# A change to a kernel

A Trainium2 kernel in raw Bass. Each change is traced through the code before it is run; then its result is given, and at the end why.

## The inputs

From the reference program:

~~~python
D_MODEL = 2048
BATCH = 1
SEQ = 512
DEPTH = 1
N_MIXERS = 2
NSA_HEADS = 16
NSA_GROUPS = 4
NSA_HEAD_DIM = 128
NSA_REP = NSA_HEADS // NSA_GROUPS
CMP_LEN = 32
CMP_STRIDE = 16
SEL_BLOCK = 64
N_SELECT = 16
WINDOW = 512
Q_BLOCK = 128
NSA_IN = NSA_HEADS * NSA_HEAD_DIM + 6 * NSA_GROUPS * NSA_HEAD_DIM + 3 * NSA_HEADS
ML_HEADS = 8
ML_V_DIM = D_MODEL // ML_HEADS
ML_QK_DIM = ML_V_DIM // 2
ML_CHUNK = 64
ML_IN = 2 * ML_HEADS * ML_QK_DIM + 2 * ML_HEADS * ML_V_DIM + 2 * ML_HEADS
D_FF = -(-8 * D_MODEL // (3 * 256)) * 256
EPS = 1e-6
NEG_INIT = -1e30
kernel_name = 'hybrid_nsa_mlstm_swiglu_trunk'
_drawn_inputs = setup_inputs
def setup_inputs(seed: int = 0) -> dict:
    key = jax.random.key(seed)
    ks = jax.random.split(key, 24)
    n_nsa = sum(1 for i in range(DEPTH) if i % N_MIXERS == 0)
    n_ml = sum(1 for i in range(DEPTH) if i % N_MIXERS == 1)
    dh = NSA_HEAD_DIM
    f32 = jnp.float32
    def nrm(k, shape, scale):
        return jax.random.normal(k, shape, f32) * scale
    f_bias = jnp.linspace(3.0, 6.0, ML_HEADS, dtype=f32)
    b_if = jnp.concatenate([nrm(ks[14], (n_ml, ML_HEADS), 0.1),
                            f_bias[None, :] + nrm(ks[15], (n_ml, ML_HEADS), 0.1)], axis=-1)
    return {
        'x': nrm(ks[0], (BATCH, SEQ, D_MODEL), 1.0),
        'norm_mix_g': 1.0 + nrm(ks[1], (DEPTH, D_MODEL), 0.02),
        'norm_ffn_g': 1.0 + nrm(ks[2], (DEPTH, D_MODEL), 0.02),
        'nsa_w_in': nrm(ks[3], (n_nsa, D_MODEL, NSA_IN), D_MODEL ** -0.5),
        'nsa_b_gate': nrm(ks[4], (n_nsa, 3 * NSA_HEADS), 0.1),
        'nsa_q_norm_g': 1.0 + nrm(ks[5], (n_nsa, dh), 0.02),
        'nsa_k_norm_g': 1.0 + nrm(ks[6], (n_nsa, 3, dh), 0.02),
        'nsa_cmp_pos': nrm(ks[7], (n_nsa, 2, CMP_LEN, dh), 0.1),
        'nsa_cmp_w1': nrm(ks[8], (n_nsa, 2, CMP_LEN * dh, dh), (CMP_LEN * dh) ** -0.5),
        'nsa_cmp_b1': nrm(ks[9], (n_nsa, 2, dh), 0.02),
        'nsa_cmp_w2': nrm(ks[10], (n_nsa, 2, dh, dh), dh ** -0.5),
        'nsa_w_out': nrm(ks[11], (n_nsa, NSA_HEADS * dh, D_MODEL), (NSA_HEADS * dh) ** -0.5),
        'ml_w_in': nrm(ks[12], (n_ml, D_MODEL, ML_IN), D_MODEL ** -0.5),
        'ml_b_if': b_if,
        'ml_out_norm_g': 1.0 + nrm(ks[13], (n_ml, ML_HEADS * ML_V_DIM), 0.02),
        'ml_w_out': nrm(ks[16], (n_ml, ML_HEADS * ML_V_DIM, D_MODEL), (ML_HEADS * ML_V_DIM) ** -0.5),
        'ffn_w_gate': nrm(ks[17], (DEPTH, D_MODEL, D_FF), D_MODEL ** -0.5),
        'ffn_w_up': nrm(ks[18], (DEPTH, D_MODEL, D_FF), D_MODEL ** -0.5),
        'ffn_w_down': nrm(ks[19], (DEPTH, D_FF, D_MODEL), D_FF ** -0.5),
    }
def setup_inputs(seed=0):
    import zlib
    import numpy as np
    out = dict(_drawn_inputs(seed))
    spreads = {}
    factors = {'norm_mix_g': 8.0,
     'norm_ffn_g': 3.832,
     'nsa_b_gate': 7.011,
     'nsa_q_norm_g': 8.0,
     'nsa_k_norm_g': 8.0,
     'nsa_cmp_b1': 8.0}
    for name, (base, spread) in spreads.items():
        noise = np.random.default_rng([zlib.crc32(name.encode()), seed]).standard_normal(out[name].shape)
        drawn = base * np.exp(spread * noise) if base else spread * noise
        out[name] = __import__('jax').numpy.asarray(drawn.astype(out[name].dtype))
    for name, factor in factors.items():
        out[name] = (out[name] * factor).astype(out[name].dtype)
    return out
~~~

## The kernel

This version passes the check below. Parts that the changes do not touch are left out, as marked.

~~~python
import concourse.bass as bass
from concourse import mybir
from contextlib import ExitStack
P = 128
S, D = 512, 2048
HEADS, GROUPS, DH = 16, 4, 128
REP = HEADS // GROUPS
CMP_LEN, CMP_STRIDE = 32, 16
N_CMP = (S - CMP_LEN) // CMP_STRIDE + 1
CPAD = 32
SEL_BLOCK, N_SELECT, WINDOW = 64, 16, 512
D_FF = 5632
EPS = 1e-6
MASKED = -2.0 ** 100
FLOOR = -2.0 ** 66
TT = S // P
# ... lines 17 to 41 left out
OWN = LAST * REP
STEPS = REP * 2 * TT
# ... lines 44 to 51 left out
KSUM_AT, KB_AT, KB2_AT, QSUM_AT, KSPLIT_AT = 13, 17, 19, 26, STEPS - 2
assert S // SEL_BLOCK <= N_SELECT and WINDOW >= S
assert sum(FILL_P, HEAD_FILL) + TAIL_P == list(range(2 * P_UNITS)) and len(FILL_P) == STEPS
assert sum(FILL_A, HEAD_FILL) + TAIL_A + [END_A] == list(range(48)) and len(FILL_A) == STEPS
def nsa_swiglu_block(nc, x, mix_g, ffn_g, w_in, b_gate, q_g, k_g, cmp_pos, cmp_w1, cmp_b1, cmp_w2,
                     w_out, w_gate, w_up, w_down, out):
    f32, f32r, bf16 = mybir.dt.float32, mybir.dt.float32r, mybir.dt.bfloat16
    ACT, ALU, AX = mybir.ActivationFunctionType, mybir.AluOpType, mybir.AxisListType
    NC4 = N_CMP * GROUPS
    ctx = ExitStack()
    with ctx:
        def sb(name, shape, dt=f32):
            return ctx.enter_context(nc.sbuf_tensor(name, shape, dt))
        def over(name, shape, at, dt=f32):
            return nc.alloc_sbuf_tensor_at(name, shape, dt, offset=at)
        def sem(name):
            return ctx.enter_context(nc.semaphore(name))
        hTh, hTl = sb("hTh", [P, KD, S], f32r), sb("hTl", [P, KD, S], f32r)
        raw = sb("raw", [P, RAW, UNIT])
        wh, wl = sb("wh", [P, RING, UNIT], f32r), sb("wl", [P, RING, UNIT], f32r)
        x_rows = sb("x_rows", [P, TT, D])
        ot = x_rows[:, :, :].rearrange("p t d -> p (t d)").rearrange("p (h s) -> p h s", s=S)
        x2 = x_rows
        q_at = nc.sbuf_base
        qh, ql = sb("qh", [P, REP, S], f32r), sb("ql", [P, REP, S], f32r)
        kh, kl = sb("kh", [P, 2, S], f32r), sb("kl", [P, 2, S], f32r)
        vh, vl = sb("vh", [P, TT, 2 * DH], f32r), sb("vl", [P, TT, 2 * DH], f32r)
        CB = [P, CMP_STRIDE, S // CMP_STRIDE + 2, GROUPS]
# ... lines 80 to 86 left out
        kst, vst = sb("kst", [P, 2, S]), sb("vst", [P, 2, S])
        gain_row = over("gain_row", [P, D], stage_at)
        ffn_work = over("ffn_work", [P, 4, S], stage_at)
        pbuf = sb("pbuf", [P, 2, S])
        PT_AT = [0, 3, 6, 4]
        pt_at = nc.sbuf_base
        pth, ptl = sb("pth", [P, 10, P], f32r), sb("ptl", [P, 10, P], f32r)
        w2 = over("w2", [P, 2, DH], pt_at)
        hdn = over("hdn", [P, N_CMP, GROUPS], pt_at + 1024)
        hdn3 = over("hdn3", [P, GROUPS, 3, CPAD], pt_at + 1536)
        rows = over("rows", [P, P], pt_at + 3072)
# ... lines 98 to 107 stand in the diff
        bgate = sb("bgate", [P, NG])
        gates = sb("gates", [P, TT, NG])
        gates_g = sb("gates_g", [P, TT, 3 * REP])
        hb = sb("hb", [P, 2])
        kch, kcl = sb("kch", [P, GROUPS, CPAD], f32r), sb("kcl", [P, GROUPS, CPAD], f32r)
        kcg = sb("kcg", [P, 2, CPAD], f32r)
        pc3 = sb("pc3", [P, TT, 3, CPAD])
# ... lines 115 to 125 stand in the diff
        rows_loaded, gain_loaded, gain2_loaded = sem("rows_loaded"), sem("gain_loaded"), sem("gain2_loaded")
        w2_loaded, bgate_loaded = sem("w2_loaded"), sem("bgate_loaded")
        x_loaded = [sem(f"x_loaded{t}") for t in range(TT)]
# ... lines 129 to 135 stand in the diff
        rowsT_done, cols_ready, pos_hi, pos_lo = sem("rowsT_done"), sem("cols_ready"), sem("pos_hi"), sem("pos_lo")
        gateT_copied, gates_done = sem("gateT_copied"), sem("gates_done")
        gate_arg, gate_exp, gates_ready = sem("gate_arg"), sem("gate_exp"), sem("gates_ready")
        c_hi, c_lo, hb_ready, gelu_done = sem("c_hi"), sem("c_lo"), sem("hb_ready"), sem("gelu_done")
        kc_done, kc_sq, kc_raw, kcsum_done, kc_den = (sem(n) for n in ("kc_done", "kc_sq", "kc_raw", "kcsum_done", "kc_den"))
        kc_root, kc_diag, kcb_done, kc_norm = sem("kc_root"), sem("kc_diag"), sem("kcb_done"), sem("kc_norm")
        kc_hi, kc_lo, vc_done, vc_hi, vc_ready = (sem(n) for n in ("kc_hi", "kc_lo", "vc_done", "vc_hi", "vc_ready"))
        vst_ready, ksq_ready, kst_ready, ksum_done = sem("vst_ready"), sem("ksq_ready"), sem("kst_ready"), sem("ksum_done")
        k_den, k_root, kdiag_ready, kb_done, k_norm = (sem(n) for n in ("k_den", "k_root", "kdiag_ready", "kb_done", "k_norm"))
        q_hi, q_lo, qsq_ready, qsum_done = sem("q_hi"), sem("q_lo"), sem("qsq_ready"), sem("qsum_done")
        q_den, rqn_ready, k_hi, k_lo, v_hi, v_lo = (sem(n) for n in ("q_den", "rqn_ready", "k_hi", "k_lo", "v_hi", "v_lo"))
        group_ready, cs_done, cs_ready, c_exp, pc_ready = (sem(n) for n in ("group_ready", "cs_done", "cs_ready", "c_exp", "pc_ready"))
        trc_done, ptc_hi, ptc_ready = sem("trc_done"), sem("ptc_hi"), sem("ptc_ready")
        s_done, nb_ready, exp_done, p_ready = sem("s_done"), sem("nb_ready"), sem("exp_done"), sem("p_ready")
        tr_done, pt_hi, pt_lo, pv_done, o_ready = (sem(n) for n in ("tr_done", "pt_hi", "pt_lo", "pv_done", "o_ready"))
        ot_hi, ot_lo, own_hi, own_lo = sem("ot_hi"), sem("ot_lo"), sem("own_hi"), sem("own_lo")
        x2a_added, x2b_added, x2_sq = sem("x2a_added"), sem("x2b_added"), sem("x2_sq")
        h2_ready, h2T_banks, h2T_hi, h2T_lo = sem("h2_ready"), sem("h2T_banks"), sem("h2T_hi"), sem("h2T_lo")
        r2_den, r2_root, r2_diag, rb_done = sem("r2_den"), sem("r2_root"), sem("r2_diag"), sem("rb_done")
        gs_ready, silu_done, m_ready, m_hi, m_lo = (sem(n) for n in ("gs_ready", "silu_done", "m_ready", "m_hi", "m_lo"))
        down_loaded = [sem(f"down_loaded{i}") for i in range(4)]
        t3_loaded, t3_summed, t1_summed = sem("t3_loaded"), sem("t3_summed"), sem("t1_summed")
        sums_ready, m_sums = sem("sums_ready"), sem("m_sums")
        y_added, stored = sem("y_added"), sem("stored")
# ... lines 160 to 166 left out
        def wait(eng, s, base, per=0, i=0):
            eng.wait_ge(s, i * per + base if per else base)
        def ended(halves):
            return [w // 2 for w in halves if w % 2]
        class Own:
            def __init__(self, eng):
                self.eng, self.base, self.local, self.per, self.i = eng, 0, 0, 0, 0
            def done(self, ins):
                ins.then_inc(vector_done, 1)
                self.local += 1
            def settle(self):
                wait(self.eng, vector_done, self.base + self.local, self.per, self.i)
            def enter(self, i, per):
                self.base += self.local
                self.local, self.per, self.i = 0, per, i
            def leave(self, turns):
                assert self.local == self.per, (self.local, self.per)
                self.base += turns * self.per
# ... lines 185 to 188 left out
        def pt_tiles(i, pt):
            t, bk = i % TT, bank(4 + i % 2)
            if t < TT - 1:
                return [(pt[:, t:t + 3 * t + 1:3, :], bk[:, 0:(t + 1) * P].rearrange("p (k c) -> p k c", c=P))]
            return [(pt[:, t:t + 7:3, :], bk[:, 0:t * P].rearrange("p (k c) -> p k c", c=P)),
                    (pt[:, PT_AT[t] + t, :], bk[:, t * P:(t + 1) * P])]
# ... lines 195 to 202 left out
        def _(sp):
# ... lines 204 to 253 left out
            def down_block(r, s, i, quad):
                dst, done = (t3[:, :], t3_loaded) if r == W12_COPY else (down[:, r, :], down_loaded[r])
                r = 1 if r == W12_COPY else r
                c, col = r // 2, quad * 1024 + r % 2 * 512
                for b in range(2):
                    src = w_down_v[c][:, bass.ds(i * 2 + s, 1), b, col:col + 512].rearrange("p s n -> p (s n)")
                    sp.dma_start(dst[:, b * 512:(b + 1) * 512], src).then_inc(done, 16)
# ... lines 261 to 286 left out
            for quad in range(2):
                for done, row, half in ((2, 0, 0), (5, 2, 1), (6, 0, 1), (7, 2, 0)):
                    at = (slice(None), slice(row, row + 2), slice(quad * 1024 + half * 512, quad * 1024 + half * 512 + 512))
                    sp.wait_ge(y_added, (SLABS - 1) * DOWN + quad * QUAD + done)
# ... lines 291 to 293 left out
        def _(pool):
# ... lines 295 to 298 left out
            pool.memset(ident[:, :], 0.0).then_inc(zeroed, 1)
            pool.memset(causal[:, :], 0.0).then_inc(zeroed, 1)
            pool.memset(causal_cmp[:, :, :], 0.0).then_inc(zeroed, 1)
            pool.memset(inv128[:, :], 1.0 / P).then_inc(zeroed, 1)
            pool.memset(neg_half[:, :], -0.5).then_inc(zeroed, 1)
            pool.memset(kch[:, :, :].bitcast(f32), 0.0).then_inc(zeroed, 1)
            pool.memset(kcl[:, :, :].bitcast(f32), 0.0).then_inc(zeroed, 1)
            pool.memset(hdn3[:, :, :, N_CMP:], 0.0).then_inc(zeroed, 1)
# ... lines 307 to 313 stand in the diff
                               channel_multiplier=1).then_inc(consts_ready, 1)
            pool.dma_start(bgate[:, :], b_gate.to_broadcast([P, NG])).then_inc(bgate_loaded, 16)
            pool.dma_start(w2[:, :, :], cmp_w2[0].rearrange("t p d -> p t d")).then_inc(w2_loaded, 16)
            def inverse_root(ap, done):
                n, m = ap.shape
                pool.tensor_tensor(ap, ap, neg_half[0:n, 0:1].to_broadcast([n, m]), ALU.pow).then_inc(done, 1)
            for t in range(TT):
                pool.wait_ge(rms_den, t + 1)
# ... lines 322 to 324 left out
            def group_roots(p):
                wait(pool, k_den, 1, 1, p)
                inverse_root(krr[:, :], k_root)
                for b in range(2):
                    wait(pool, q_den, b + 1, 2, p)
                    inverse_root(rqn[:, b * 2 * TT:(b + 1) * 2 * TT], rqn_ready)
# ... lines 331 to 340 left out
            for turn in range(2 * SLABS):
                pool.wait_ge(down_loaded[0], 32 * (turn + 1))
                pool.wait_ge(down_loaded[1], 32 * (turn + 1))
                pool.dma_start(down[:, 1, :], down[:, 0, :], accum_op=ALU.add).then_inc(t1_summed, 16)
                pool.wait_ge(down_loaded[3], 32 * (turn + 1))
                pool.wait_ge(t3_loaded, 32 * (turn + 1))
                pool.dma_start(t3[:, :], down[:, 3, :], accum_op=ALU.add).then_inc(t3_summed, 16)
        @block.scalar
        def _(act):
# ... lines 350 to 381 left out
            for ty in range(2):
                for j in range(CMP_UNITS):
# ... lines 384 to 389 left out
                    if n == CMP_UNITS + 8:
                        act.wait_ge(units_used, n + 1)
                        copy(pbuf[:, 0, :], bank(5)).then_inc(gateT_copied, 1)
                    split(n + RING)
                    if n == CMP_UNITS:
                        act.wait_ge(kc_done, 1)
                        square(sq[:, 0, 0:NC4], bank(6)[:, 0:NC4]).then_inc(kc_sq, 1)
                    if n == CMP_UNITS + 7:
                        act.wait_ge(kc_norm, 1)
                        copy(kch[:, :, 0:N_CMP], sq[:, 0, 0:NC4].rearrange("p (c g) -> p g c", g=GROUPS))\
                            .then_inc(kc_hi, 1)
                    if j == CMP_UNITS - 1:
# ... lines 402 to 408 left out
                        for dst in dsts:
                            last = nc.scalar.activation(dst, src, ACT.Gelu_apprx_tanh, bias=hb[:, ty:ty + 1])
# ... lines 411 to 415 left out
            def keys_out(per, i, p):
                wait(act, units_used, P0 + 8, per, i)
                for b in range(2):
                    square(sq[:, b, :], bank(proj_bank(p, 1) + b)).then_inc(ksq_ready, 1)
            def queries_out(per, i, p, h0):
# ... lines 421 to 425 left out
                for h in (h0, h0 + 1):
                    src = bank(proj_bank(p, 2 + h0 // 2) + h - h0)
                    copy(qh[:, h, :], src).then_inc(q_hi, 1)
                    square(sq[:, h - h0, :], src).then_inc(qsq_ready, 1)
            def keys_split(p):
                wait(act, k_norm, 2, 2, p)
                copy(kh[:, :, :], kst[:, :, :]).then_inc(k_hi, 1)
# ... lines 433 to 436 left out
            for u in range(P_UNITS):
# ... lines 438 to 449 left out
                if u == 2:
                    act.wait_ge(gate_arg, 1)
                    nc.scalar.activation(gates[:, :, :], gates[:, :, :], ACT.Exp, scale=-1.0).then_inc(gate_exp, 1)
                if u == 12:
                    keys_split(0)
            values_split(0)
            def attention(g, fill, tail, last):
                def compressed_exp():
# ... lines 458 to 468 stand in the diff
                    if i >= TT and i % TT == 0:
                        wait(act, pv_done, i // TT, 2 * REP, g)
                    for dst, src in pt_tiles(i, pth):
                        last = copy(dst, src)
                    last.then_inc(pt_hi, 1)
                def head_out(h):
                    wait(act, pv_done, 2 * (h + 1), 2 * REP, g)
                    if last:
                        copy(hTh[:, OWN + h, :], bank(1)).then_inc(own_hi, 1)
                    else:
                        copy(ot[:, bass.ds(g * REP + h, 1), :].rearrange("p a b -> p (a b)"), bank(1))\
# ... lines 480 to 482 left out
                def after(j):
                    ends = () if last else (V_AT, K_AT, Q_AT)
                    return ([] if j in ends else ended(fill[j])) + (ended(fill[j - 1]) if j - 1 in ends else [])
# ... lines 486 to 500 left out
                for i in range(1, STEPS + 1):
                    if i < STEPS:
# ... lines 503 to 506 left out
                    if j % 8 == 0 and j < STEPS:
                        wait(act, trc_done, j // 8 + 1, REP, g)
# ... lines 509 to 519 left out
                    if not last:
                        if j == KSPLIT_AT:
                            wait(act, s_done, STEPS, STEPS, g)
# ... lines 523 to 525 left out
                head_out(REP - 1)
# ... lines 527 to 536 left out
            for c in range(4):
# ... lines 538 to 541 left out
                for t in range(TT):
# ... lines 543 to 545 left out
                    nc.scalar.activation(pbuf[:, 0, :], x2[:, t, c * 512:(c + 1) * 512], ACT.Square,
# ... lines 547 to 552 left out
            def down_split(n, s, i, j):
# ... lines 554 to 558 left out
                elif o in (3, 4):
                    src, done = ((down[:, 1, :], t1_summed), (t3[:, :], t3_summed))[o - 3]
                    wait(act, done, 16 * (turn + 1), 64, i)
                else:
                    src, done = (down[:, 0, :], T2_DONE) if o == 2 else (down[:, 2, :], T4_DONE)
                    wait(act, sums_ready, 2 * turn + done, 8, i)
# ... lines 565 to 591 left out
            slab(MIXED, DOWNS[:RING], F0 + G_UNITS + (SLABS - 2) * TURN, SLABS - 1, 0)
            slab(DOWNS, [], F0 + G_UNITS + (SLABS - 1) * TURN, SLABS, 0)
        @block.vector
        def _(dve):
            own = Own(dve)
            def lo(dst, src, hi, done):
                nc.vector.tensor_tensor(dst, src, hi.bitcast(f32), ALU.subtract).then_inc(done, 1)
# ... lines 599 to 606 stand in the diff
                    .then_inc(rms_den, 1)
                if t == 0:
                    dve.wait_ge(gain_loaded, 16)
                dve.wait_ge(rms_root, t + 1)
                nc.vector.scalar_tensor_tensor(out=x_rows[:, t, :], in0=x_rows[:, t, :], scalar=rr[:, t:t + 1],
                                               in1=gain_row[:, :], op0=ALU.mult, op1=ALU.mult).then_inc(h_ready, 1)
            def hidden_columns(t):
# ... lines 614 to 629 left out
            for ty in range(2):
                for j in range(CMP_UNITS):
                    n = ty * CMP_UNITS + j
                    if n == 4:
# ... lines 634 to 636 left out
                        own.done(nc.vector.tensor_scalar(gains[:, :], cols[:, 67:70], cols[:, 66:67], None, ALU.mult))
                    if j == 4:
                        dve.wait_ge(units_used, n)
                        for part, at in ((0, 0), (1, S // CMP_STRIDE + 1)):
# ... lines 641 to 652 left out
                    if n == CMP_UNITS:
                        dve.wait_ge(kc_sq, 1)
                        nc.vector.tensor_scalar(sq[:, 1, 0:NC4], bank(6)[:, 0:NC4], gains[:, 0:1], None, ALU.mult)\
                            .then_inc(kc_raw, 1)
                    if n == CMP_UNITS + 2:
                        dve.wait_ge(kcsum_done, 1)
                        nc.vector.tensor_scalar(krr[0:NC4, 0:1], bank(7)[0:NC4, 0:1], EPS, P ** -2.0, ALU.add, ALU.mult)\
                            .then_inc(kc_den, 1)
                    if n == CMP_UNITS + 4:
                        dve.wait_ge(kc_root, 1)
                        nc.vector.tensor_scalar(sq[0:NC4, 0, 0:NC4], ident[0:NC4, 0:NC4], krr[0:NC4, 0:1], None, ALU.mult)\
                            .then_inc(kc_diag, 1)
                    if n == CMP_UNITS + 6:
                        dve.wait_ge(kcb_done, 1)
                        dve.wait_ge(kc_raw, 1)
                        nc.vector.tensor_tensor(sq[:, 0, 0:NC4], sq[:, 1, 0:NC4], bank(7)[:, 0:NC4], ALU.mult)\
                            .then_inc(kc_norm, 1)
                    if n == CMP_UNITS + 8:
                        dve.wait_ge(kc_hi, 1)
                        lo(kcl[:, :, 0:N_CMP], sq[:, 0, 0:NC4].rearrange("p (c g) -> p g c", g=GROUPS),
                           kch[:, :, 0:N_CMP], kc_lo)
                    if j == CMP_UNITS - 1:
                        dve.wait_ge(units_used, n + 1)
                        own.done(nc.vector.tensor_tensor(hb[:, ty:ty + 1], bank(4)[:, 0:1], cols[:, 64 + ty:65 + ty],
                                                         ALU.add))
                        own.settle()
                        nc.vector.tensor_tensor(hb[:, ty:ty + 1], bank(4)[:, S // 4:S // 4 + 1], hb[:, ty:ty + 1],
                                                ALU.add).then_inc(hb_ready, 1)
# ... lines 681 to 694 left out
            def keys_norm(p, b):
                wait(dve, kst_ready, 2, 2, p)
                wait(dve, kb_done, b + 1, 2, p)
                nc.vector.tensor_tensor(kst[:, b, :], kst[:, b, :], bank(0), ALU.mult).then_inc(k_norm, 1)
# ... lines 699 to 714 left out
            for u in range(P_UNITS):
# ... lines 716 to 735 left out
                if u == 2:
                    dve.wait_ge(gates_done, 1)
                    dve.wait_ge(bgate_loaded, 16)
                    nc.vector.tensor_tensor(gates[:, :, :], bank(4).rearrange("p (t c) -> p t c", t=TT)[:, :, P - NG:P],
                                            bgate[:, :].rearrange("p (a c) -> p a c", a=1).to_broadcast([P, TT, NG]),
                                            ALU.add).then_inc(gate_arg, 1)
                if u == 3:
                    dve.wait_ge(gate_exp, 1)
                    own.done(nc.vector.tensor_scalar_add(gates[:, :, :], gates[:, :, :], 1.0))
                    own.settle()
# ... lines 746 to 751 left out
            def attention(g, fill, tail, last):
                own.done(nc.vector.tensor_copy(kcg[:, 0, :], kch[:, bass.ds(g, 1), :].bitcast(f32)
                                               .rearrange("p a c -> p (a c)")))
                own.done(nc.vector.tensor_copy(kcg[:, 1, :], kcl[:, bass.ds(g, 1), :].bitcast(f32)
                                               .rearrange("p a c -> p (a c)")))
                own.done(nc.vector.tensor_copy(gates_g[:, :, :], gates[:, :, bass.ds(g * (3 * REP), 3 * REP)]))
# ... lines 758 to 764 left out
                def after(j):
                    ends = () if last else (V_AT, K_AT, Q_AT)
                    return ([] if j in ends else ended(fill[j])) + (ended(fill[j - 1]) if j - 1 in ends else [])
                def splits(units):
                    for u in units:
                        if last and u % 3 == 2:
# ... lines 771 to 773 left out
                            for b in range(2):
                                at = x2[:, 2 * b:2 * b + 2, u // 3 * 256:(u // 3 + 1) * 256]
                                nc.vector.tensor_tensor(at, at, bank(6 + b).rearrange("p (t c) -> p t c", t=2),
                                                        ALU.add).then_inc(x2a_added, 1)
                        if last:
                            split(A0 + u + RING)
                        else:
                            split(P0 + P_UNITS + u + RING, P_UNITS, g)
                if last:
# ... lines 783 to 790 stand in the diff
                    sc = ps[:, 0:2, :].rearrange("p b (i n c) -> p (b i) n c", n=2, c=CPAD)
                    wait(dve, cs_done, 1, 1, g)
                    for h in range(REP):
                        at = slice(h * TT, (h + 1) * TT)
                        last_ = nc.vector.tensor_tensor(pc[:, at, :], sc[:, at, 1, :], causal_cmp[:, :, :], ALU.add)
                    own.done(last_)
                    own.settle()
                    own.done(nc.vector.tensor_tensor(pc[:, :, :], pc[:, :, :], sc[:, :, 0, :], ALU.add))
                    own.settle()
                    own.done(nc.vector.reduce_max(cmx[:, :], pc[:, :, :], axis=AX.X))
                    own.settle()
                    own.done(nc.vector.tensor_scalar_max(cmx[:, :], cmx[:, :], FLOOR))
                    own.settle()
                    own.done(nc.vector.tensor_tensor(pc[:, :, :], pc[:, :, :], each(cmx[:, :]), ALU.subtract))
                    own.settle()
                    nc.vector.tensor_tensor(pc[:, :, :], pc[:, :, :], each(rqs[:, :]), ALU.mult).then_inc(cs_ready, 1)
                def compressed_thrice(h):
                    if h:
                        wait(dve, trc_done, h, REP, g)
                    at = slice(h * TT, (h + 1) * TT)
                    nc.vector.tensor_tensor(
                        pc3[:, :, :, :], pc[:, at, :].rearrange("p t (a c) -> p t a c", a=1).to_broadcast([P, TT, 3, CPAD]),
                        csum[:, at].rearrange("p (t a b) -> p t a b", a=1, b=1).to_broadcast([P, TT, 3, CPAD]),
                        ALU.mult).then_inc(pc_ready, 1)
                def compressed_weigh():
                    wait(dve, c_exp, 1, 1, g)
                    own.done(nc.vector.reduce_sum(csum[:, :], pc[:, :, :], axis=AX.X))
                    own.settle()
                    own.done(nc.vector.tensor_scalar_max(csum[:, :], csum[:, :], 1e-30))
                    own.settle()
                    own.done(nc.vector.reciprocal(csum[:, :], csum[:, :]))
                    own.settle()
                    gate3 = gates_g[:, :, :].rearrange("p t (h b) -> p h t b", b=3)
                    own.done(nc.vector.tensor_tensor(csum[:, :].rearrange("p (h t) -> p h t", h=REP),
                                                     csum[:, :].rearrange("p (h t) -> p h t", h=REP),
                                                     gate3[:, :, :, 0], ALU.mult))
                    own.settle()
                    compressed_thrice(0)
# ... lines 829 to 838 stand in the diff
                    wait(dve, exp_done, i + 1, STEPS, g)
                    own.done(nc.vector.tensor_scalar_max(wgt[:, e], sums[:, e], 1e-30))
                    own.settle()
# ... lines 842 to 847 stand in the diff
                    wait(dve, pt_hi, i + 1, STEPS, g)
                    for (dst, src), (hi, _) in zip(pt_tiles(i, ptl), pt_tiles(i, pth)):
                        last_ = nc.vector.tensor_tensor(dst, src, hi.bitcast(f32), ALU.subtract)
                    last_.then_inc(pt_lo, 1)
                maximum(0)
                compressed_scores()
                if last:
                    for q in range(2, OWN // 2):
                        first_out(q)
                for i in range(1, STEPS + 2):
                    if i <= STEPS:
                        weigh(i - 1)
                    if i < STEPS:
# ... lines 861 to 864 left out
                    if i % 8 == 7 and i < STEPS - 1:
# ... lines 866 to 868 left out
                    if i % 8 == 1 and i < STEPS:
                        wait(dve, ptc_hi, i // 8 + 1, REP, g)
# ... lines 871 to 897 left out
                if last:
                    dve.wait_ge(own_hi, REP)
                    lo(hTl[:, OWN + REP - 1, :], bank(1), hTh[:, OWN + REP - 1, :], own_lo)
# ... lines 901 to 903 left out
            with dve.Fori(0, LAST) as g:
                own.enter(g, DVE_GROUP)
# ... lines 906 to 912 left out
            for c in range(4):
                for half in range(2):
                    u = 2 * c + half
                    dve.wait_ge(units_used, B0 + u + 1)
                    for b in range(2):
                        at = x2[:, 2 * b:2 * b + 2, u * 256:(u + 1) * 256]
                        nc.vector.tensor_tensor(at, at, bank(4 + 2 * half + b).rearrange("p (t c) -> p t c", t=2),
                                                ALU.add).then_inc(x2b_added, 1)
# ... lines 921 to 929 left out
                nc.vector.tensor_tensor(h_rows[:, c % 2, :, :], x2[:, :, c * 512:(c + 1) * 512],
                                        gain_row[:, c * 512:(c + 1) * 512].rearrange("p (a d) -> p a d", a=1)
                                        .to_broadcast([P, TT, 512]), ALU.mult).then_inc(h2_ready, 1)
# ... lines 933 to 938 left out
            nc.vector.tensor_scalar(rr[:, :], rr[:, :], P ** -2.0, None, ALU.mult).then_inc(r2_den, 1)
# ... lines 940 to 946 left out
            def add(out_, a, b):
                nc.vector.tensor_tensor(out_, a, b, ALU.add).then_inc(sums_ready, 1)
# ... lines 949 to 969 left out
            def slab(order, after, n0, s, i):
                ahead = [(s, e) for e in order] + [(s + 1, e) for e in after]
                both = rbc[:, :].rearrange("p (a c) -> p a c", a=1).to_broadcast([P, 2, S])
                for p, (kind, j) in enumerate(order):
# ... lines 974 to 998 left out
                    for b in range(2):
                        if (kind, j) == operands_at(order, 8 * b + 7):
# ... lines 1001 to 1010 left out
                            nc.vector.tensor_tensor(n4, m1a, s2, ALU.add).then_inc(m_sums, 1)
# ... lines 1012 to 1028 left out
        def _(pe):
            def mm(out_, a, b, start=False, stop=False):
                return nc.tensor.matmul(out_, a, b, start=start, stop=stop, skip_group_check=True)
            def mm3(out_, a, b, start, stop):
                mm(out_, a[0], b[0], start=start)
                mm(out_, a[0], b[1])
                return mm(out_, a[1], b[0], stop=stop)
# ... lines 1036 to 1044 left out
            def tokens_half(n, q, half, bk, k_all=KD):
                for tt in range(2):
                    for kk in range(4):
                        k, at = 4 * q + kk, slice(kk * 256, (kk + 1) * 256)
                        ts = slice((2 * half + tt) * P, (2 * half + tt + 1) * P)
# ... lines 1050 to 1054 left out
            pe.wait_ge(consts_ready, 1)
# ... lines 1056 to 1066 left out
            def first_unit(n, tokens):
                arrive(n)
                ts = slice(tokens * S // 2, (tokens + 1) * S // 2)
# ... lines 1070 to 1089 left out
            pe.wait_ge(consts_ready, 3)
            pe.wait_ge(zeroed, 8)
            pe.wait_ge(rows_loaded, 64)
            nc.tensor.transpose(bank(4)[:, 0:70], rows[0:70, :], ident[0:70, 0:70]).then_inc(rowsT_done, 1)
            for ty in range(2):
                for j in range(CMP_UNITS):
# ... lines 1096 to 1129 left out
                    if n == CMP_UNITS + 2:
                        pe.wait_ge(kc_sq, 1)
                        mm(bank(7)[0:NC4, 0:1], sq[:, 0, 0:NC4], inv128[:, 0:1], True, True).then_inc(kcsum_done, 1)
                    if n == CMP_UNITS + 6:
                        pe.wait_ge(kc_diag, 1)
                        mm(bank(7)[:, 0:NC4], inv128[0:NC4, :], sq[0:NC4, 0, 0:NC4], True, True).then_inc(kcb_done, 1)
            def proj_half(u, half, per, i, p):
# ... lines 1137 to 1153 left out
                bk = proj_bank(p, u // 4) + half
                if u < 4:
                    tokens_half(n, u % 4, half, bk)
                else:
                    columns_half(n, u % 4, half, bk)
            def keys_sums(p):
                wait(pe, ksq_ready, 2, 2, p)
                for j in range(8):
                    last = mm(bank(0)[:, j:j + 1], sq[:, j // TT, j % TT * P:(j % TT + 1) * P], inv128[:, 0:1], True, True)
                last.then_inc(ksum_done, 1)
            def keys_bcast(p, b):
# ... lines 1165 to 1167 left out
                for t in range(TT):
                    last = mm(bank(0)[:, t * P:(t + 1) * P], inv128[:, :], diag[:, b * TT + t, :], True, True)
                last.then_inc(kb_done, 1)
            def queries_sums(p, h0):
# ... lines 1172 to 1174 left out
                for h in (h0, h0 + 1):
                    for t in range(TT):
                        last = mm(bank(0)[:, h * TT + t:h * TT + t + 1], sq[:, h - h0, t * P:(t + 1) * P],
                                  inv128[:, 0:1], True, True)
                last.then_inc(qsum_done, 1)
            for u in range(P_UNITS):
                if u == 1:
                    pe.wait_ge(gelu_done, 2)
                    pe.wait_ge(gateT_copied, 1)
                    for grp in range(GROUPS):
                        last = mm(bank(5)[0:3 * CPAD, grp * DH:(grp + 1) * DH],
                                  hdn3[:, grp, :, :].rearrange("p r c -> p (r c)"), w2[:, 1, :], True, True)
                    last.then_inc(vc_done, 1)
                if u == 2:
                    for t in range(TT):
                        last = nc.tensor.transpose(bank(4)[:, t * P:(t + 1) * P], pbuf[:, 0, t * P:(t + 1) * P],
                                                   ident[:, :])
# ... lines 1192 to 1203 left out
            def attention(g, fill, tail, last_group):
                def compressed_scores():
# ... lines 1206 to 1208 left out
                    for i in range(REP * TT):
                        h, t = i // TT, i % TT
                        ts, at = slice(t * P, (t + 1) * P), i % 8 * 2 * CPAD
                        mm(bank(i // 8)[:, at:at + 2 * CPAD], qh[:, h, ts], kcg[:, :, :].rearrange("p n c -> p (n c)"),
                           start=True)
                        last = mm(bank(i // 8)[:, at:at + CPAD], ql[:, h, ts], kcg[:, 0, :], stop=True)
                    last.then_inc(cs_done, 1)
                def scores(i):
# ... lines 1217 to 1225 stand in the diff
                        wait(pe, v_lo, 1, 1, g)
                    if b == 0:
                        wait(pe, ptc_ready, h + 1, REP, g)
                        if h and last_group:
                            pe.wait_ge(own_lo, h)
                        elif h:
                            wait(pe, o_ready, h, REP, g)
                        mm(bank(1), vcg[:, :], ptc[:, :], start=True)
                    wait(pe, pt_lo, TT * (m + 1), STEPS, g)
                    for k in range(TT):
                        vs, at = slice(b * DH, (b + 1) * DH), slice(PT_AT[k] + k, PT_AT[k] + TT)
                        last = mm3(bank(1)[:, k * P:], (vh[:, k, vs], vl[:, k, vs]),
# ... lines 1238 to 1267 left out
                for i in range(STEPS):
# ... lines 1269 to 1271 left out
                    for w in fill[i]:
                        filler(w)
                    if i % 8 == 0:
                        h = i // 8
                        wait(pe, pc_ready, h + 1, REP, g)
                        if h:
                            wait(pe, ptc_ready, h, REP, g)
# ... lines 1279 to 1282 left out
                        for tt in range(TT):
                            last = nc.tensor.transpose(bank(0)[0:3 * CPAD, tt * P:(tt + 1) * P],
                                                       pc3[:, tt, :, :].rearrange("p r c -> p (r c)"), ident[:, :])
                        last.then_inc(trc_done, 1)
                    wait(pe, p_ready, i + 1, STEPS, g)
                    if i >= 2:
                        wait(pe, pt_lo, i - 1, STEPS, g)
                    for k in range(t + 1):
                        ks = slice(k * P, (k + 1) * P)
                        last = nc.tensor.transpose(bank(4 + i % 2)[:, ks], pbuf[:, i % 2, ks], ident[:, :])
                    last.then_inc(tr_done, 1)
                    if i + 2 < STEPS:
# ... lines 1295 to 1297 left out
                    if i == KSUM_AT:
                        wait(pe, ptc_ready, KSUM_AT // 8 + 1, REP, g)
                        keys_sums(g + 1)
                    if i == KB_AT:
                        wait(pe, ptc_ready, KB_AT // 8 + 1, REP, g)
# ... lines 1303 to 1305 left out
                    if i == QSUM_AT:
                        wait(pe, ptc_ready, QSUM_AT // 8 + 1, REP, g)
# ... lines 1308 to 1316 left out
            def hidden_tiles(c):
# ... lines 1318 to 1322 left out
                for kk in range(4):
                    for t in range(TT):
                        last = nc.tensor.transpose(bank(kk + 4 * (c == 3))[:, t * P:(t + 1) * P],
                                                   h_rows[:, c % 2, t, kk * P:(kk + 1) * P], ident[:, :])
                    last.then_inc(h2T_banks, 1)
            pe.wait_ge(own_lo, REP)
            for c in range(8):
# ... lines 1330 to 1334 left out
                for half in range(2):
                    bk = 4 + 2 * (c % 2) + half
                    for tt in range(2):
                        for kk in range(4):
                            k, at = OWN + kk, slice(kk * 256, (kk + 1) * 256)
                            ts = slice((2 * half + tt) * P, (2 * half + tt + 1) * P)
                            last = mm3(bank(bk)[:, tt * 256:(tt + 1) * 256], (hTh[:, k, ts], hTl[:, k, ts]),
# ... lines 1342 to 1346 left out
            def norm_bcast():
                pe.wait_ge(r2_diag, 1)
                pe.wait_ge(h2T_lo, 13)
                for t in range(TT):
                    last = mm(bank(4)[:, t * P:(t + 1) * P], inv128[:, :], diag[:, t, :], True, True)
# ... lines 1352 to 1355 left out
            def product(n, j):
                o, b = LEFT[j % QUAD], down_bank(j)
                for tt in range(2):
                    for kk in range(2):
                        ts, at = slice(tt * P, (tt + 1) * P), slice(kk * 512, (kk + 1) * 512)
                        last = mm3(bank(b + tt), (opsh[:, kk, o, ts], opsl[:, kk, o, ts]),
# ... lines 1362 to 1386 left out
                    if s and j in (8, 9):
                        wait(pe, y_added, DOWN * s + j - 9, 2 * DOWN, i)
                    hidden_unit(n, j)
            slab(UPS, F0, 0, 0)
            with pe.Fori(0, PAIRS) as i:
                for h in range(2):
                    slab(MIXED, F0 + G_UNITS + h * TURN, 1 + h, i)
# ... lines 1394 to 1400 stand in the diff
def kernel(**inputs):
    import numpy as _np
    import concourse.bacc as _bacc
    from concourse import mybir as _mybir
    from concourse.bass_utils import run_bass_kernel_spmd as _run
    nc = _bacc.Bacc("TRN2", target_bir_lowering=False, num_devices=1)
    arrays, args = {}, []
# ... lines 1408 to 1418 left out
~~~

## The check

Each version is built for the chip and then run in the instruction-level simulator with its race detector on. The run must end, and the outputs must be finite and agree with the reference within bounds. A version can fail by a data race, a semaphore race, a deadlock, NaN or inf, wrong values, a read of memory that it has not written, or a refusal by the build. The simulator fills memory that was never written with NaN and refuses most reads of bytes that still belong to an earlier tile.

## Change 1, to the kernel above

~~~diff
--- before.py
+++ after.py
@@ -98,10 +98,10 @@
         sq = sb("sq", [P, 2, S])
         diag = sq[:, :, :].rearrange("p a s -> p (a s)").rearrange("p (j c) -> p j c", c=P)
         rbc = over("rbc", [P, S], nc.sbuf_base - 4 * S)
-        ident, ident16 = sb("ident", [P, P]), sb("ident16", [P, P], bf16)
+        ident = sb("ident", [P, P])
         inv128 = sb("inv128", [P, P])
         neg_half = sb("neg_half", [P, 1])
-        causal = sb("causal", [P, P], bf16)
+        causal = sb("causal", [P, S], bf16)
         causal_cmp = sb("causal_cmp", [P, TT, CPAD], bf16)
         cols = sb("cols", [P, 72])
         gains = sb("gains", [P, 3])
@@ -115,11 +115,11 @@
         vc, vcg = sb("vc", [3 * CPAD, GROUPS, DH], f32r), sb("vcg", [3 * CPAD, DH], f32r)
         pc = sb("pc", [P, REP * TT, CPAD])
         ptc = sb("ptc", [3 * CPAD, S], f32r)
-        rqs, rqn = sb("rqs", [P, REP * TT]), sb("rqn", [P, REP * TT])
+        rqs, rqn, nrq = (sb(n, [P, REP * TT]) for n in ("rqs", "rqn", "nrq"))
         krr = sb("krr", [P, 8])
         ss, rr = sb("ss", [P, 16]), sb("rr", [P, 4])
         cmx, csum = sb("cmx", [P, REP * TT]), sb("csum", [P, REP * TT])
-        nmax, nb, sums, wgt = (sb(n, [P, 2]) for n in ("nmax", "nb", "sums", "wgt"))
+        nb, sums, wgt = (sb(n, [P, 2]) for n in ("nb", "sums", "wgt"))
         ps = ctx.enter_context(nc.psum_tensor("ps", [P, 8, S], f32))
         def bank(b):
             return ps[:, b, :]
@@ -129,7 +129,7 @@
         x2_loaded = sem("x2_loaded")
         raw_loaded = [sem(f"raw_loaded{i}") for i in range(RAW)]
         hi_ready, lo_ready, units_used = sem("hi_ready"), sem("lo_ready"), sem("units_used")
-        zeroed, consts_ready, ident16_ready = sem("zeroed"), sem("consts_ready"), sem("ident16_ready")
+        zeroed, consts_ready = sem("zeroed"), sem("consts_ready")
         vector_done = sem("vector_done")
         ss_done, rms_den, rms_root, h_ready = sem("ss_done"), sem("rms_den"), sem("rms_root"), sem("h_ready")
         hT_banks, hT_hi, hT_lo = sem("hT_banks"), sem("hT_hi"), sem("hT_lo")
@@ -307,7 +307,7 @@
             pool.wait_ge(zeroed, 8)
             pool.affine_select(out=ident[:, :], in_=ident[:, :], compare_op=ALU.not_equal, fill=1.0, base=0,
                                pattern=[[-1, P]], channel_multiplier=1).then_inc(consts_ready, 1)
-            pool.affine_select(out=causal[:, :], in_=causal[:, :], compare_op=ALU.is_ge, fill=MASKED, base=0,
+            pool.affine_select(out=causal[:, S - P:], in_=causal[:, S - P:], compare_op=ALU.is_ge, fill=MASKED, base=0,
                                pattern=[[-1, P]], channel_multiplier=1).then_inc(consts_ready, 1)
             pool.affine_select(out=causal_cmp[:, :, :], in_=causal_cmp[:, :, :], compare_op=ALU.is_ge,
                                fill=MASKED, base=-(CMP_LEN - 1), pattern=[[P, TT], [-CMP_STRIDE, CPAD]],
@@ -458,11 +458,10 @@
                     wait(act, cs_ready, 1, 1, g)
                     nc.scalar.activation(pc[:, :, :], pc[:, :, :], ACT.Exp).then_inc(c_exp, 1)
                 def probs(i):
-                    t, m = i % TT, i // (2 * TT) * TT + i % TT
-                    nk = (t + 1) * P
+                    nk = (i % TT + 1) * P
                     wait(act, nb_ready, i + 1, STEPS, g)
-                    nc.scalar.activation(pbuf[:, i % 2, 0:nk], bank(2 + i % 2)[:, 0:nk], ACT.Exp,
-                                         bias=nb[:, i % 2:i % 2 + 1], scale=rqs[:, m:m + 1],
+                    nc.scalar.activation(pbuf[:, i % 2, 0:nk], pbuf[:, i % 2, 0:nk], ACT.Exp,
+                                         bias=nb[:, i % 2:i % 2 + 1], scale=-1.0,
                                          accum_out=sums[:, i % 2:i % 2 + 1]).then_inc(exp_done, 1)
                 def pt_part(i):
                     wait(act, tr_done, i + 1, STEPS, g)
@@ -599,8 +598,6 @@
             def split(n, per=0, i=0):
                 wait(dve, hi_ready, n + 1, per, i)
                 lo(wl[:, n % RING, :], raw[:, n % RAW, :], wh[:, n % RING, :], lo_ready)
-            dve.wait_ge(consts_ready, 1)
-            nc.vector.tensor_copy(ident16[:, :], ident[:, :]).then_inc(ident16_ready, 1)
             def norm(t):
                 dve.wait_ge(ss_done, t + 1)
                 nc.vector.tensor_scalar(rr[:, t:t + 1], ss[:, t:t + 1], 1.0 / D, EPS, ALU.mult, ALU.add)\
@@ -783,8 +780,10 @@
                     first_out(0)
                     first_out(1)
                 wait(dve, rqn_ready, 2, 2, g)
+                own.done(nc.vector.tensor_scalar(nrq[:, :], rqn[:, :], -1.0, None, ALU.mult))
+                own.settle()
+                wait(dve, s_done, 1, STEPS, g)
                 own.done(nc.vector.tensor_copy(rqs[:, :], rqn[:, :]))
-                own.settle()
                 def each(ap):
                     return ap.rearrange("p (i a) -> p i a", a=1).to_broadcast([P, REP * TT, CPAD])
                 def compressed_scores():
@@ -829,10 +828,8 @@
                 def maximum(i):
                     nk = (i % TT + 1) * P
                     e, m = slice(i % 2, i % 2 + 1), i // (2 * TT) * TT + i % TT
-                    wait(dve, s_done, i + 1, STEPS, g)
-                    own.done(nc.vector.tensor_reduce(nmax[:, e], bank(2 + i % 2)[:, 0:nk], AX.X, ALU.max, negate=True))
-                    own.settle()
-                    nc.vector.tensor_scalar(nb[:, e], nmax[:, e], rqs[:, m:m + 1], None, ALU.mult).then_inc(nb_ready, 1)
+                    nc.vector.tensor_tensor_reduce(pbuf[:, i % 2, 0:nk], bank(2 + i % 2)[:, 0:nk], causal[:, S - nk:],
+                                                   nrq[:, m:m + 1], 3e38, ALU.add, ALU.min, nb[:, e]).then_inc(nb_ready, 1)
                 def weigh(i):
                     h, b, t = i // (2 * TT), i // TT % 2, i % TT
                     nk, e = (t + 1) * P, slice(i % 2, i % 2 + 1)
@@ -842,6 +839,8 @@
                     own.done(nc.vector.reciprocal(wgt[:, e], wgt[:, e]))
                     own.settle()
                     gate = gates_g[:, t, 3 * h + 1 + b:3 * h + 2 + b]
+                    if i + 1 < STEPS:
+                        wait(dve, s_done, i + 2, STEPS, g)
                     nc.vector.tensor_scalar(pbuf[:, i % 2, 0:nk], pbuf[:, i % 2, 0:nk], wgt[:, e], gate, ALU.mult, ALU.mult)\
                         .then_inc(p_ready, 1)
                 def pt_part(i):
@@ -1217,9 +1216,9 @@
                     h, b, t = i // (2 * TT), i // TT % 2, i % TT
                     ts, nk, bk = slice(t * P, (t + 1) * P), (t + 1) * P, bank(2 + i % 2)
                     if i >= 2:
-                        wait(pe, exp_done, i - 1, STEPS, g)
-                    mm3(bk[:, 0:nk], (qh[:, h, ts], ql[:, h, ts]), (kh[:, b, 0:nk], kl[:, b, 0:nk]), True, False)
-                    mm(bk[:, t * P:nk], ident16[:, :], causal[:, :], stop=True).then_inc(s_done, 1)
+                        wait(pe, nb_ready, i - 1, STEPS, g)
+                    mm3(bk[:, 0:nk], (qh[:, h, ts], ql[:, h, ts]), (kh[:, b, 0:nk], kl[:, b, 0:nk]), True, True)\
+                        .then_inc(s_done, 1)
                 def values(m):
                     h, b = m // 2, m % 2
                     if m == 0:
@@ -1394,7 +1393,7 @@
             for s in (SLABS - 2, SLABS - 1):
                 slab(MIXED, F0 + G_UNITS + (s - 1) * TURN, s, 0)
             slab(DOWNS, F0 + G_UNITS + (SLABS - 1) * TURN, SLABS, 0)
-DVE_GROUP = 4 + 5 + 4 + 3 * STEPS
+DVE_GROUP = 4 + 6 + 4 + 2 * STEPS
 _INS = ['x', 'norm_mix_g', 'norm_ffn_g', 'nsa_w_in', 'nsa_b_gate', 'nsa_q_norm_g', 'nsa_k_norm_g', 'nsa_cmp_pos',
         'nsa_cmp_w1', 'nsa_cmp_b1', 'nsa_cmp_w2', 'nsa_w_out', 'ffn_w_gate', 'ffn_w_up', 'ffn_w_down']
 _OUTS = [((1, 512, 2048), 'float32')]
~~~

### Trace

1. The diff, hunk by hunk.
 - `ident16` goes; `causal` widens from [P,128] to [P,512] bf16.
 - `nrq` [P,16] is added; `nmax` goes.
 - The semaphore `ident16_ready` goes.
 - `affine_select` acts on `causal[:, S - P:]`.
 - `probs` reads `pbuf` in place of banks 2/3, with scale -1.0.
 - The DVE start loses its wait on `consts_ready` and the ident16 copy.
 - The attention prelude gains `nrq`, a settle and an `s_done` wait, and loses the settle after `rqs`.
 - `maximum` becomes one `tensor_tensor_reduce` into `pbuf[:, i % 2]` and `nb`.
 - `weigh` gains a wait `s_done` i+2.
 - `scores` waits `nb_ready` instead of `exp_done`, and the causal matmul goes.
 - `DVE_GROUP` changes.

2. Mask contents. `pool.memset(causal[:, :], 0.0)` covers all 512 columns and `pool.wait_ge(zeroed, 8)` follows it. The select then writes columns 384..511. For t=0, nk=128 and `causal[:, S - nk:]` is columns 384..511, the triangle alone. For t=2, nk=384 gives columns 128..511: 256 zeros, then the triangle on the diagonal block. For t=3 it is the full width. That is the same mask the removed matmul added at `t * P:nk`, so every shape matches.

3. Who orders DVE's reads of `causal` and `ident` now that `dve.wait_ge(consts_ready, 1)` is gone? PE has `pe.wait_ge(consts_ready, 3)` before the transpose that increments `rowsT_done`. Three increments exist, so 3 means all three selects are complete. All later PE work follows that wait, and `s_done` comes from PE; DVE waits `s_done` 1 before the first `maximum(0)`. For `ident`, the DVE read at `kc_diag` follows `kc_root`, and behind it `kcsum_done`, which PE issues after the same wait. Both reads are ordered through semaphores. Whether a left-out line still names `ident16_ready` or `nmax` cannot be seen.

4. Arithmetic. Read as (in0 + in1) * scale with a min that starts from 3e38, pbuf = -rq*(s+mask) and nb = min = -max(rq*s). `probs` then computes exp(-pbuf + nb) = exp(rq*(s+mask) - max), the intended softmax numerator. Masked entries give about +2^100*rq in pbuf, finite in fp32, and exp of its negative is 0. The diagonal entry is never masked, so the minimum is finite. With gains of 8 the scores reach several hundred; rounding the product adds an error of about 1e-5 to the exponent. The values hold.

5. Operand legality. The instruction has one PSUM input (`bank(2 + i % 2)`) and one SBUF input (`causal`). The Trainium skill's PSUM page allows VectorE at most one tensor input from PSUM and does not count pointer scalars, so `nrq[:, m:m + 1]` is within that. Output and accumulator are fp32 in SBUF. Whether the builder takes an AP in that argument place is not printed; the Trainium skill does not say.

6. `pbuf` is now written by DVE. Is the transpose of step i-2, which reads the same slot, finished when `maximum(i)` writes? `weigh(i-1)` waits `exp_done` i only, and in ACT's apparent order that would cover tr_done for step i-3 alone. The new wait in `weigh(i-1)` is `s_done` i+1, meaning scores(i) is complete. On PE, iteration i-2 issues the transposes of step i-2, then under `if i + 2 < STEPS:` comes scores(i). The Trainium skill's TensorE page states that matmuls start and complete in program order, and a transpose is a matmul. So `s_done` i+1 covers the transposes of i-2. Concretely, `maximum(2)` writes pbuf[0]; `weigh(1)` waited `s_done` 3, which is scores(2), behind transposes(0). For `maximum(31)`, `weigh(30)` waits `s_done` 32, behind transposes(29). `maximum(1)` follows `weigh(0)` with `s_done` 2.

7. `maximum(0)` has no wait of its own. The prelude has `wait(dve, s_done, 1, STEPS, g)`, so scores(0) of this group is complete; it supplies both bank 2 and the clearance. In a later group, PE's transposes(30) and (31) of the earlier group come earlier in PE's order, and DVE has passed `pt_hi` for them in its own `pt_part`. In the first group, the gate transposes that read `pbuf[:, 0]` are closed by `dve.wait_ge(gates_done, 1)`.

8. Does the wait inside `weigh(i)`, which now stands before `p_ready`, make a cycle? It needs scores(i+1), issued in PE iteration i-1. That iteration waits `p_ready` i, from weigh(i-1), and scores(i+1) waits `nb_ready` i, from maximum(i-1); both stand earlier on DVE. For i=0 it needs scores(1), which must precede the PE loop since the loop issues from 2 up; the issuing line is left out. For i=30, scores(31) comes in iteration 29. i=31 is exempt by `if i + 1 < STEPS`. The old `maximum(i+1)` waited the same count, with only weigh's scaling between, and scores(i+1) does not depend on that scaling. No cycle appears.

9. PSUM reuse. `wait(pe, nb_ready, i - 1, STEPS, g)` before scores(i) means maximum(i-2) has finished reading bank 2+i%2. ACT no longer reads those banks in `probs`. For i<2 in a later group, PE has passed `p_ready` 32, behind exp 31 and maximum 31. The matmul group starts with `start` and `mm3` returns the last product, which carries `stop` and `s_done`.

10. `nb` and `sums`. maximum(i) overwrites nb[i%2] last read by probs(i-2); `weigh(i-1)` waited `exp_done` i, so probs(i-1) and the earlier ones are complete. probs(i) rewrites sums[i%2] after `nb_ready` i+1, which follows weigh(i-2)'s settled read. ACT's in-place write of `pbuf` starts after `nb_ready`, so after DVE's write.

11. `nrq` and `rqs`. `nrq` is settled before any reader. `rqs` has lost its settle; its only printed reader left is the last multiply of `compressed_scores`, preceded by settles whose count includes the `rqs` copy. The old `nrq` readers of an earlier group lie behind `exp_done` 32. `rqn` is refilled later on DVE, after those settles.

12. Counts. Prelude: two kcg, gates_g, nrq, rqs = 5; compressed scores 5; weighing 4; per step 2. That is 14 + 64 = 78, and `4 + 6 + 4 + 2 * STEPS` = 78, so `leave` holds. Space: +768 - 256 + 64 - 8 = +568 bytes per partition; RAW, RING and UNIT are left out, so no total can be formed.

13. Weighing. No fault stands in the printed lines. The riskiest new access is DVE's write of `pbuf[:, i % 2, 0:nk]` in `maximum`, against PE's transposes of two steps before; `wait(dve, s_done, i + 2, STEPS, g)` in `weigh` closes it. What remains is the builder's acceptance of the new instruction and the unseen space margin. The forecast is a pass.

Verdict before the run: it passes the check (chance of passing: 82 in 100).

### Result

The version passed the check. It also gave the right result on a Trainium2 chip.

## Why change 1 passed

A near version produced NaN or inf:

~~~text
NonfiniteError: dt.float32@ps_set+1024:[[4096, 128], [1, 128]]_acted has 6744 nonfinite elements, 41.162109375%
~~~

From that version to this one (the hunks that bear on the fault; 8 others are left out):

~~~diff
--- before.py
+++ after.py
@@ -459,9 +459,8 @@
                     nc.scalar.activation(pc[:, :, :], pc[:, :, :], ACT.Exp).then_inc(c_exp, 1)
                 def probs(i):
-                    t, m = i % TT, i // (2 * TT) * TT + i % TT
-                    nk = (t + 1) * P
+                    nk = (i % TT + 1) * P
                     wait(act, nb_ready, i + 1, STEPS, g)
-                    nc.scalar.activation(pbuf[:, i % 2, 0:nk], bank(2 + i % 2)[:, 0:nk], ACT.Exp,
-                                         bias=nb[:, i % 2:i % 2 + 1], scale=rqs[:, m:m + 1],
+                    nc.scalar.activation(pbuf[:, i % 2, 0:nk], pbuf[:, i % 2, 0:nk], ACT.Exp,
+                                         bias=nb[:, i % 2:i % 2 + 1], scale=-1.0,
                                          accum_out=sums[:, i % 2:i % 2 + 1]).then_inc(exp_done, 1)
                 def pt_part(i):
@@ -784,6 +781,8 @@
                     first_out(1)
                 wait(dve, rqn_ready, 2, 2, g)
+                own.done(nc.vector.tensor_scalar(nrq[:, :], rqn[:, :], -1.0, None, ALU.mult))
+                own.settle()
+                wait(dve, s_done, 1, STEPS, g)
                 own.done(nc.vector.tensor_copy(rqs[:, :], rqn[:, :]))
-                own.settle()
                 def each(ap):
                     return ap.rearrange("p (i a) -> p i a", a=1).to_broadcast([P, REP * TT, CPAD])
@@ -830,8 +829,6 @@
                     nk = (i % TT + 1) * P
                     e, m = slice(i % 2, i % 2 + 1), i // (2 * TT) * TT + i % TT
-                    wait(dve, s_done, i + 1, STEPS, g)
-                    own.done(nc.vector.tensor_tensor_reduce(pbuf[:, i % 2, 0:nk], bank(2 + i % 2)[:, 0:nk], sq[:, 0, 0:nk], 1.0, -1e30, ALU.add, ALU.max, nmax[:, e]))
-                    own.settle()
-                    nc.vector.tensor_scalar(nb[:, e], nmax[:, e], rqs[:, m:m + 1], None, ALU.mult).then_inc(nb_ready, 1)
+                    nc.vector.tensor_tensor_reduce(pbuf[:, i % 2, 0:nk], bank(2 + i % 2)[:, 0:nk], causal[:, S - nk:],
+                                                   nrq[:, m:m + 1], 3e38, ALU.add, ALU.min, nb[:, e]).then_inc(nb_ready, 1)
                 def weigh(i):
                     h, b, t = i // (2 * TT), i // TT % 2, i % TT
~~~

The place where this version could most easily break is the sign of the softmax bias. `nrq` is `rqn` times -1.0, so `nrq[:, m:m + 1], 3e38, ALU.add, ALU.min, nb[:, e]` writes -rq*(s+mask) to `pbuf` and its minimum, -max(rq*s), to `nb`. `probs` with `scale=-1.0` then forms exp(rq*(s+mask) - max), whose argument is at most about zero. Masked entries give 0.

The near version reduced with `1.0, -1e30, ALU.add, ALU.max, nmax[:, e]`, with nothing like the original's `negate=True`, and multiplied by the positive `rqs`. Its bias was +max, so the exponent grew towards twice the maximum. It also added `sq[:, 0, 0:nk]`, scratch that holds squares, which likely raised the bias further; the sign alone is enough.

The message fits. Offset 1024 in `ps` is bank 2 (512 fp32 a bank), and 128 by 128 is a step with t = 0, of which `probs(0)` is the first. 6744 of 16384 elements is 41.162109375%. The triangle leaves 128*129/2 = 8256 unmasked, so most of these overflowed, while the masked ones likely went to 0. The deciding rule is that ACTIVATE computes func(scale * in + bias), so the bias must be minus the scaled maximum.

The trace in hindsight. The forecast was right. Step 4 decided it: it derived -rq*(s+mask), the minimum and the resulting exponent, exactly what the near version got wrong in sign. Recounted: 5 + 5 + 4 + 64 = 78 equals 4 + 6 + 4 + 64, and +768 - 256 + 64 - 8 = 568 bytes. The result settles step 5's doubt over the AP scalar, step 12's over space, and step 3's over left-out names. Step 8 rested on a left-out line for scores(1); steps 7 and 11 rested partly on left-out lines for the `pt_part` calls and the `rqn` refill. "Several hundred" in step 4 is an estimate.

To carry over. When a negated max reduction is replaced by a fused reduce that feeds an exponential's bias, carry the sign through scale, reduction and bias, and confirm that the largest exponent argument is about zero.
